# A change to a kernel

A Trainium2 kernel in raw Bass. Each change is traced through the code before it is run; then its result is given, and at the end why.

## The inputs

From the reference program:

~~~python
D_MODEL = 1024
BATCH = 1
SEQ = 256
DEPTH = 2
DEC_BATCH = 8
DEC_SEQ = 16
PAST_LEN = 512
CHUNK = 64
QBLK = 128
N_MIXERS = 2
N_MLA = (DEPTH + 1) // 2
N_RET = DEPTH // 2
MLA_HEADS = D_MODEL // 128
QK_NOPE = 128
QK_ROPE = 64
V_HEAD = 128
Q_LORA = 3 * D_MODEL // 8
KV_LORA = D_MODEL // 4
MLA_SCALE = (QK_NOPE + QK_ROPE) ** -0.5
RET_HEADS = 4
RET_DK = D_MODEL // RET_HEADS
RET_DV = 2 * D_MODEL // RET_HEADS
FFN_DIM = 256 * ((8 * D_MODEL // 3 + 255) // 256)
EPS = 1e-6
ROPE_THETA = 10000.0
kernel_name = 'mla_retention_macaron_stream_step'
_drawn_inputs = setup_inputs
def setup_inputs(seed: int = 0) -> dict:
    key = jax.random.key(seed)
    ks = iter(jax.random.split(key, 40))
    D, F = D_MODEL, FFN_DIM
    def nrm(shape, scale=1.0):
        return jax.random.normal(next(ks), shape, jnp.float32) * scale
    def gain(shape):
        return 1.0 + 0.01 * jax.random.normal(next(ks), shape, jnp.float32)
    return {
        'x_prompt': nrm((BATCH, SEQ, D)),
        'x_sample': nrm((DEC_BATCH, DEC_SEQ, D)),
        'cache_ckv': nrm((N_MLA, DEC_BATCH, PAST_LEN, KV_LORA)),
        'cache_kpe': nrm((N_MLA, DEC_BATCH, PAST_LEN, QK_ROPE)),
        'state_ret': nrm((N_RET, DEC_BATCH, RET_HEADS, RET_DK, RET_DV)),
        'norm_ffn1': gain((DEPTH, D)),
        'w_ffn1_gate': nrm((DEPTH, D, F), D ** -0.5),
        'w_ffn1_up': nrm((DEPTH, D, F), D ** -0.5),
        'w_ffn1_down': nrm((DEPTH, F, D), F ** -0.5),
        'norm_mix': gain((DEPTH, D)),
        'w_dq': nrm((N_MLA, D, Q_LORA), D ** -0.5),
        'q_norm': gain((N_MLA, Q_LORA)),
        'w_uq': nrm((N_MLA, Q_LORA, MLA_HEADS * (QK_NOPE + QK_ROPE)), Q_LORA ** -0.5),
        'w_dkv': nrm((N_MLA, D, KV_LORA + QK_ROPE), D ** -0.5),
        'kv_norm': gain((N_MLA, KV_LORA)),
        'w_uk': nrm((N_MLA, KV_LORA, MLA_HEADS, QK_NOPE), KV_LORA ** -0.5),
        'w_uv': nrm((N_MLA, KV_LORA, MLA_HEADS, V_HEAD), KV_LORA ** -0.5),
        'w_o_mla': nrm((N_MLA, MLA_HEADS * V_HEAD, D), (MLA_HEADS * V_HEAD) ** -0.5),
        'w_ret_in': nrm((N_RET, D, 2 * RET_HEADS * RET_DK + 2 * RET_HEADS * RET_DV), D ** -0.5),
        'ret_gn': gain((N_RET, RET_HEADS * RET_DV)),
        'w_ret_out': nrm((N_RET, RET_HEADS * RET_DV, D), (RET_HEADS * RET_DV) ** -0.5),
        'norm_ffn2': gain((DEPTH, D)),
        'w_ffn2_gate': nrm((DEPTH, D, F), D ** -0.5),
        'w_ffn2_up': nrm((DEPTH, D, F), D ** -0.5),
        'w_ffn2_down': nrm((DEPTH, F, D), F ** -0.5),
        'norm_final': gain((D,)),
    }
def setup_inputs(seed=0):
    import zlib
    import numpy as np
    out = dict(_drawn_inputs(seed))
    spreads = {}
    factors = {'norm_ffn1': 6.905,
     'norm_mix': 3.635,
     'q_norm': 8.0,
     'kv_norm': 5.83,
     'ret_gn': 64.0,
     'norm_ffn2': 21.911,
     'norm_final': 31.365}
    for name, (base, spread) in spreads.items():
        noise = np.random.default_rng([zlib.crc32(name.encode()), seed]).standard_normal(out[name].shape)
        drawn = base * np.exp(spread * noise) if base else spread * noise
        out[name] = jnp.asarray(drawn.astype(out[name].dtype))
    for name, factor in factors.items():
        out[name] = (out[name] * factor).astype(out[name].dtype)
    return out
~~~

## The kernel

This version passes the check below. Parts that the changes do not touch are left out, as marked.

~~~python
from contextlib import ExitStack
import concourse.bass as bass
import numpy as np
from concourse import mybir
from concourse.alu_op_type import AluOpType as ALU
F32 = mybir.dt.float32
F32R = mybir.dt.float32r
ACT = mybir.ActivationFunctionType
AX = mybir.AxisListType
P = 128
D_MODEL, SEQ, DEPTH, DEC_BATCH, DEC_SEQ, PAST_LEN = 1024, 256, 2, 8, 16, 512
CHUNK, QBLK = 64, 128
MLA_HEADS, NOPE, ROPE, Q_LORA, KV_LORA = D_MODEL // 128, 128, 64, 3 * D_MODEL // 8, D_MODEL // 4
MLA_SCALE = (NOPE + ROPE) ** -0.5
RET_HEADS = 4
RET_DK, RET_DV = D_MODEL // RET_HEADS, 2 * D_MODEL // RET_HEADS
# ... lines 17 to 19 left out
T = SEQ + DEC_BATCH * DEC_SEQ
TT = T // P
# ... lines 22 to 24 left out
KV = KV_LORA // P
# ... lines 26 to 37 left out
def stream_kernel(nc, a, out):
    ctx = ExitStack()
    with ctx:
        def sb(name, shape, dt=F32, where=ctx):
            return where.enter_context(nc.sbuf_tensor(name, shape, dt))
# ... lines 43 to 48 left out
        def sem(name):
            if name not in sems:
                sems[name] = ctx.enter_context(nc.semaphore(name))
            return sems[name]
        X = sb("X", [P, KD, T])
        XH = sb("XH", [P, KD, T], F32R)
        XL = sb("XL", [P, KD, T], F32R)
        RAW = sb("RAW", [P, 2, SLOT])
# ... lines 57 to 59 left out
        ident = sb("ident", [P, P])
# ... lines 61 to 65 left out
        bank = [ctx.enter_context(nc.psum_tensor(f"bank{i}", [P, 512], F32)) for i in range(8)]
        gate_ps, up_ps, down_ps, norm_ps, misc_ps = bank[0:2], bank[2:4], bank[4:6], bank[6], bank[7]
# ... lines 68 to 80 left out
        def load(sp, c, s, pieces):
            if not (isinstance(c, int) and c < 2):
                sp.wait_ge(lo_done, c - 1)
            for (lo, hi), src in pieces:
                dst = RAW[:, s, lo:hi].rearrange("p (k n) -> p k n", n=src.shape[2])
# ... lines 86 to 143 left out
        def gain_rows(name, li):
            src = a[name][li] if li is not None else a[name]
            return src.rearrange("(k p) -> k p", p=P)
        def start_sp(sp, ffn):
# ... lines 148 to 157 left out
            for name, li in GAINS[1:]:
                src = gain_rows(name, li)
# ... lines 160 to 208 left out
        class Ffn:
# ... lines 210 to 240 left out
            def pe(self, pe):
                def gate_pair(i, first):
                    for j in (0, 1):
                        s = (self.c0 + j) % 2
                        pe.wait_ge(lo_done, self.c0 + j + 2 * i + 1)
                        for part, ps in ((0, gate_ps[j]), (1, up_ps[j])):
                            if not first:
                                pe.wait_ge(self.act_done if part else self.scaled, 2 * i + (self.n0 + j - 1))
                            def w(W, k):
                                at = (part * KD + k) * P
# ... lines 251 to 282 left out
            def act(self, act):
                def gate_pair(i, widths):
                    for j in (0, 1):
# ... lines 286 to 290 left out
                        act.activation(tile(AH, n), au[:, j, :], ACT.Copy).then_inc(self.ah_done, 1)
# ... lines 292 to 316 left out
            def dve(self, dve):
                def gate_pair(i, widths):
                    for j in (0, 1):
# ... lines 320 to 323 left out
                        dve.tensor_tensor(gs[:, j, :], gate_ps[j][:, 0:T], rsb[:, 0:T], ALU.mult).then_inc(self.scaled, 1)
                        dve.wait_ge(self.silu_scaled, n + (self.n0 + 1))
                        dve.wait_ge(multiplied, c + 1)
                        dve.tensor_tensor(au[:, j, :], up_ps[j][:, 0:T], si[:, j, :], ALU.mult).then_inc(self.act_done, 1)
# ... lines 328 to 359 left out
            def pool(self, pool):
                pool.wait_ge(sem("rs"), self.s + 1)
                with pool.Fori(0, KF // 2) as i:
                    for j in (0, 1):
                        pool.wait_ge(self.silu_done, 2 * i + (self.n0 + j + 1))
                        pool.tensor_tensor(si[:, j, :], si[:, j, :], rsb[:, 0:T], ALU.mult).then_inc(self.silu_scaled, 1)
                norm_sums_pool(pool, self.s + 1)
        TOKEN_COLUMNS = slice(T, T + TT)
        def gain_y(act, m):
            act.wait_ge(sem(f"x_ready{N_NORMS - 1}"), m + 1)
            act.activation(gs[:, m % 2, :], X[:, m, :], ACT.Copy, scale=gain(FINAL_GAIN + m)).then_inc(sem("y_gained"), 1)
        def turn_y(pe, m, slot):
# ... lines 372 to 374 left out
            for t in range(TT):
                mm = pe.transpose(gate_ps[slot][:, t * P:(t + 1) * P], gs[:, slot, t * P:(t + 1) * P], ident[:, :])
            mm.then_inc(sem("y_turned"), 1)
        def take_y(act, m):
            act.wait_ge(sem("y_turned"), m + 1)
            act.activation(ytok[:, :, m * P:(m + 1) * P],
                           gate_ps[m % 2][:, 0:T].rearrange("p (t n) -> p t n", n=P), ACT.Copy).then_inc(sem("y_taken"), 1)
# ... lines 382 to 384 left out
        def end_act(act):
# ... lines 386 to 388 left out
            act.activation(ytok[:, 1, :], ytok[:, 1, :], ACT.Copy, scale=rsb[:, T + 1:T + 2]).then_inc(sem("y_done1"), 1)
        def end_dve(dve):
# ... lines 391 to 393 left out
            for t in (0, 2):
                dve.tensor_scalar(ytok[:, t, :], ytok[:, t, :], rsb[:, T + t:T + t + 1], None, ALU.mult).then_inc(sem("y_done0"), 1)
        def end_sp(sp):
            for t in range(TT):
                sp.wait_ge(sem(f"y_done{t % 2}"), t // 2 + 1)
                dst = out["y_prompt"][0, t * P:(t + 1) * P, :] if t < SEQ // P else \
                    out["y_sample"].rearrange("b s d -> (b s) d")
                sp.dma_start(dst, ytok[:, t, :]).then_inc(sem("stored"), 16)
        NP = SEQ // QBLK
        SC = NP * (NP + 1) // 2 * QBLK
        NC = PAST_LEN // P
# ... lines 405 to 423 stand in the diff
                cqh = sb("cqh", [P, KQ, T], F32R, r1)
                cql = sb("cql", [P, KQ, T], F32R, r1)
                ckv = sb("ckv", [P, KV, T], F32, r1)
                pe_raw = sb("pe_raw", [P, T], F32, r1)
                pe_cos = sb("pe_cos", [P, T], F32, r1)
                pe_sin = sb("pe_sin", [P, T], F32, r1)
                rq = sb("rq", [P, T], F32, r1)
                rkv = sb("rkv", [P, T], F32, r1)
                acc_q = sb("acc_q", [P, T], F32, r1)
                acc_kv = sb("acc_kv", [P, T], F32, r1)
            with ExitStack() as r2:
# ... lines 435 to 449 stand in the diff
            def __init__(self, s, c0, next_widths):
                self.s, self.c0 = s, c0
                self.widths = [SLOT] * 3 + [KQ * UQ] * 4 + [SLOT] * (KD // 2) + list(next_widths)
            def look_act(self, act, q):
                c = self.c0 + q + 2
# ... lines 455 to 459 left out
            def sp(self, sp):
# ... lines 461 to 474 left out
                sp.dma_start(wuk[:, :, :], a["w_uk"][0].rearrange("(k p) h n -> p k (h n)", p=P)).then_inc(sem("wuk_in"), 16)
# ... lines 476 to 480 left out
            def sp_attention(self, sp):
                sp.wait_ge(multiplied, self.c0 + 7)
                sp.wait_ge(sem("m_rope"), 3 + 3 * 4)
                for b in range(DEC_BATCH):
                    if b == NCB:
                        for t in range(TT):
                            sp.wait_ge(sem("m_tok"), t + 1)
                            for o, n, lo, hi in (("ckv", KV_LORA, 0, KV_LORA), ("kpe", ROPE, KV_LORA, LR)):
                                if t < SEQ // P:
                                    dst = out[f"new_{o}_prompt"][0, 0, t * P:(t + 1) * P, :]
                                else:
                                    dst = out[f"new_{o}_sample"][0].rearrange("b s d -> (b s) d")
                                sp.dma_start(dst, tok[:, t, lo:hi]).then_inc(sem("stored"), 16)
                    if b >= NCB:
                        sp.wait_ge(sem("m_olat"), b - NCB + 1)
                    sp.dma_start(cc[:, b % NCB, :, :],
                                 a["cache_ckv"][0, b].rearrange("(p k) d -> p k d", k=NC)).then_inc(sem(f"cc_in{b % NCB}"), 16)
                    sp.dma_start(cp[:, b % NCB, :, :],
                                 a["cache_kpe"][0, b].rearrange("(p k) d -> p k d", k=NC)).then_inc(sem(f"cc_in{b % NCB}"), 16)
            def pe(self, pe):
# ... lines 501 to 519 left out
                def q_sum():
                    pe.wait_ge(sem("m_acc_q"), KQ)
                    pe.matmul(norm_ps[:, 0:T], ones[:, :], acc_q[:, :], start=True, stop=True).then_inc(sem("m_ssq"), 1)
                pe.wait_ge(sem("m_proj"), 2)
                projection(2, KD, XH, XL, two, False, q_sum)
                def rotate(n):
# ... lines 526 to 530 left out
                    pe.matmul(misc_ps[:, 0:T], rot, pe_raw[:, :], start=True, stop=True).then_inc(sem("m_turned"), 1)
                for g in range(4):
                    q, s = 3 + g, (c0 + 3 + g) % 2
                    pe.wait_ge(lo_done, c0 + q + 1)
                    for part in range(3):
# ... lines 536 to 542 left out
                        if part == 1 and g == 0:
                            pe.wait_ge(sem("m_acc_kv"), KV)
                            pe.wait_ge(sem("m_var_q"), 1)
                            pe.matmul(norm_ps[:, 0:T], ones[:, :], acc_kv[:, :], start=True, stop=True).then_inc(sem("m_sskv"), 1)
# ... lines 547 to 554 left out
                for g in range(KD // 2):
# ... lines 556 to 560 left out
                    for part, ps in enumerate((gate_ps[g % 2], up_ps[g % 2])):
                        def w(W, k):
                            return two(W[:, s, :], part, k)
                        for k in range(KD):
                            if g == 0 and part == 0:
                                pe.wait_ge(sem("m_ol"), MLA_HEADS + k // 4 + 1)
# ... lines 567 to 574 left out
            def pe_prompt(self, pe):
# ... lines 576 to 585 left out
                pe.wait_ge(sem("m_ckvT"), KV)
# ... lines 587 to 595 left out
                for t in range(TT):
# ... lines 597 to 604 left out
                    pe.transpose(ps[:, KV_LORA:KV_LORA + P], kpT[:, t * P:(t + 1) * P], ident[:, :]).then_inc(sem("m_tok_turned"), 1)
# ... lines 606 to 614 left out
                def scores(h):
                    pe.wait_ge(sem("m_kn"), h + 1)
                    if h == 0:
                        pe.wait_ge(sem("m_rope"), 3 + 3 * 4)
                    if h >= 2:
                        pe.wait_ge(sem("m_exp"), 2 * (h - 1))
                    ps = up_ps[h % 2]
                    at = 0
                    for blk in range(NP):
                        n, q0 = (blk + 1) * QBLK, blk * QBLK
                        pe.matmul(ps[:, at:at + n], qn[:, h, q0:q0 + QBLK], kn[:, h % 2, 0:n], start=True, stop=False)
                        mm = pe.matmul(ps[:, at:at + n], qp[:, h, q0:q0 + QBLK], kpT[:, 0:n], start=False, stop=True)
                        at += n
                    mm.then_inc(sem("m_scores"), 1)
                def turn(h):
                    pe.wait_ge(sem("m_pr"), 2 * (h + 1))
                    if h < 2:
                        pe.wait_ge(sem("m_tok"), TT)
                    if h >= 2:
                        pe.wait_ge(sem("m_prT"), h - 1)
                    for i in range(SC // P):
                        mm = pe.transpose(down_ps[h % 2][:, i * P:(i + 1) * P], pr[:, h % 2, i * P:(i + 1) * P], ident[:, :])
                    mm.then_inc(sem("m_prTurned"), 1)
                def mix(h):
                    ps = (norm_ps, misc_ps)[h % 2]
                    pe.wait_ge(sem("m_prT"), h + 1)
                    if h < 2:
                        pe.wait_ge(sem("m_val_out"), 4)
                    if h >= 2:
                        pe.wait_ge(sem("m_ol"), h - 1)
                    at = 0
                    for blk in range(NP):
                        for k in range(blk + 1):
                            mm = pe.matmul(ps[:, blk * QBLK:(blk + 1) * QBLK], val[:, k, h * P:(h + 1) * P],
                                           prT[:, h % 2, at:at + P], start=(k == 0), stop=(k == blk))
                            at += P
                    mm.then_inc(sem("m_mixed"), 1)
                def sample_queries(i):
# ... lines 653 to 737 stand in the diff
                        h = 4 * i + e
                        for t in range(KV):
                            mm = pe.matmul(ps[:, e * P:(e + 1) * P], wuv[:, t, h * P:(h + 1) * P], lat[:, t, :, h, :],
                                           start=(t == 0), stop=(t == KV - 1))
                    mm.then_inc(sem("m_vout"), 1)
            def act(self, act):
                for q in range(3):
# ... lines 745 to 748 left out
                    for t in ((0, 1), (2,), ())[q]:
                        act.wait_ge(sem("m_proj"), t + 1)
                        act.activation(cqh[:, t, :], cq[:, t, :], ACT.Copy, scale=gain(Q_GAIN + t)).then_inc(sem("m_cqh"), 1)
# ... lines 752 to 756 left out
                for i, ps in enumerate((gate_ps[0], gate_ps[1], up_ps[0], up_ps[1])):
                    act.wait_ge(sem("m_wukT"), i + 1)
                    act.activation(wukT[:, 2 * i:2 * i + 2, :].rearrange("p h n -> p (h n)"), ps[:, :], ACT.Copy).then_inc(sem("m_wukT_out"), 1)
                act.wait_ge(sem("m_rope"), 3 + 3 * 4)
                for i, ps in enumerate((down_ps[0], down_ps[1], norm_ps, misc_ps)):
                    act.wait_ge(sem("m_val"), i + 1)
                    act.activation(val[:, i // 2, (i % 2) * 512:(i % 2 + 1) * 512], ps[:, :], ACT.Copy).then_inc(sem("m_val_out"), 1)
                for t in range(TT):
                    act.wait_ge(sem("m_tok_turned"), t + 1)
                    act.activation(tok[:, t, :], down_ps[t % 2][:, 0:LR], ACT.Copy).then_inc(sem("m_tok"), 1)
                def sample_queries(i):
                    act.wait_ge(sem("m_qlat"), i + 1)
                    ps = (gate_ps[0], gate_ps[1], up_ps[0], up_ps[1])[i]
                    for t in range(KV):
# ... lines 771 to 780 stand in the diff
                            act.wait_ge(sem("m_scores"), i - 1)
                        act.activation(kn[:, i % 2, :], gate_ps[i % 2][:, 0:SEQ], ACT.Copy).then_inc(sem("m_kn"), 1)
                    h = i - 3
# ... lines 784 to 789 stand in the diff
                        if h >= 2:
                            act.wait_ge(sem("m_mixed"), h - 1)
                        act.activation(prT[:, h % 2, :], down_ps[h % 2][:, 0:SC], ACT.Copy).then_inc(sem("m_prT"), 1)
                    h = i - 1
                    if 0 <= h < MLA_HEADS:
                        act.wait_ge(sem("m_negmax"), h + 1)
                        if h >= 2:
                            act.wait_ge(sem("m_prTurned"), h - 1)
                        at = 0
                        for blk in range(NP):
                            n = (blk + 1) * QBLK
                            act.activation(pr[:, h % 2, at:at + n], up_ps[h % 2][:, at:at + n], ACT.Exp,
# ... lines 802 to 832 stand in the diff
                                   ACT.Copy).then_inc(sem("m_oh"), 1)
                for q in range(7, 6 + KD // 2):
                    self.look_act(act, q)
                act.wait_ge(sem("stored"), 16 * 2 * TT)
                act.wait_ge(multiplied, self.c0 + self.N_CHUNKS)
# ... lines 838 to 841 left out
            def dve(self, dve):
# ... lines 843 to 845 left out
                def root(ss, name, n):
                    dve.wait_ge(sem(ss), 1)
                    dve.tensor_scalar(var[:, 0:T], norm_ps[:, 0:T], 1.0 / n, EPS, ALU.mult, ALU.add).then_inc(sem(name), 1)
                    dve.wait_ge(sem(name), 1)
                    dve.reciprocal(var[:, 0:T], var[:, 0:T]).then_inc(sem(name), 1)
                for q in range(3):
                    for part in range(2):
# ... lines 853 to 856 left out
                        dve.tensor_tensor(targets[t], (gate_ps, up_ps)[part][q % 2][:, 0:T], rsb[:, 0:T], ALU.mult)\
                           .then_inc(sem("m_proj"), 1)
                    self.look_dve(dve, q)
                    for t in ((0, 1), (2,), ())[q]:
                        dve.wait_ge(sem("m_cqh"), t + 1)
                        dve.scalar_tensor_tensor(cql[:, t, :], cq[:, t, :], gain(Q_GAIN + t), cqh[:, t, :].bitcast(F32),
                                                 ALU.mult, ALU.subtract).then_inc(sem("m_cql"), 1)
                def turned_by_sin(n):
# ... lines 865 to 869 left out
                    dve.tensor_tensor(pe_sin[:, :], misc_ps[:, 0:T], msin, ALU.mult).then_inc(sem("m_turn_read"), 1)
                turned_by_sin(0)
                dve.wait_ge(sem("m_rq"), 1)
                for g in range(4):
                    q = 3 + g
                    for part in range(3):
# ... lines 876 to 878 left out
                        dst = qn[:, 2 * g + part, :] if part < 2 else pe_raw[:, :]
                        dve.tensor_tensor(dst, (gate_ps, up_ps, down_ps)[part][q % 2][:, 0:T], rq[:, :], ALU.mult)\
# ... lines 881 to 885 left out
                    turned_by_sin(g + 1)
                    if g >= 2:
                        self.look_dve(dve, q)
                    if g == 1:
                        dve.wait_ge(sem("m_rkv"), 1)
# ... lines 891 to 898 stand in the diff
                                          ALU.subtract).then_inc(sem("m_ol"), 1)
                    h = i - 1
                    if 0 <= h < MLA_HEADS:
                        dve.wait_ge(sem("m_scores"), h + 1)
                        at = 0
                        for blk in range(NP):
                            n = (blk + 1) * QBLK
                            dve.tensor_reduce(stat[:, h % 2, blk:blk + 1], up_ps[h % 2][:, at:at + n], AX.X, ALU.max)\
                               .then_inc(sem("m_max"), 1)
                            at += n
                        dve.wait_ge(sem("m_max"), 2 * (h + 1))
                        dve.tensor_scalar(stat[:, h % 2, 2:4], stat[:, h % 2, 0:2], -MLA_SCALE, None, ALU.mult)\
                           .then_inc(sem("m_negmax"), 1)
                        dve.wait_ge(sem("m_exp"), 2 * (h + 1))
                        dve.reciprocal(stat[:, h % 2, 6:8], stat[:, h % 2, 4:6]).then_inc(sem("m_inv"), 1)
                        dve.wait_ge(sem("m_inv"), h + 1)
                        at = 0
                        for blk in range(NP):
                            n = (blk + 1) * QBLK
# ... lines 918 to 952 stand in the diff
                                      XH[:, 4 * i:4 * i + 4, SEQ:T].bitcast(F32), ALU.subtract).then_inc(sem("m_ol"), 1)
                for g in range(KD // 2):
                    for part in range(2):
                        m = 2 * g + part
                        dve.wait_ge(*((multiplied, c0 + 7 + g + 1) if part else (sem("m_o_part0"), g + 1)))
                        dve.tensor_tensor(X[:, m, :], X[:, m, :], (gate_ps, up_ps)[part][g % 2][:, 0:T], ALU.add)\
# ... lines 959 to 961 left out
                dve.wait_ge(sem("stored"), 16 * 2 * TT)
# ... lines 963 to 966 left out
            def pool(self, pool):
                pool.wait_ge(multiplied, self.c0)
                pool.wait_ge(sem("acc"), KD * (self.s + 1))
                pool.memset(qp[ROPE:P, :, :], 0.0).then_inc(sem("m_mask"), 1)
                pool.memset(kpT[ROPE:P, :], 0.0).then_inc(sem("m_mask"), 1)
                for blk in range(NP):
                    row, q0 = MASK_ROW[blk], blk * QBLK
                    pool.wait_ge(sem("m_mask"), 2 + 2 * blk)
                    pool.memset(qp[row:row + 1, :, q0:q0 + CHUNK], 1.0).then_inc(sem("m_mask"), 1)
                    pool.wait_ge(sem("m_mask"), 3 + 2 * blk)
                    pool.memset(kpT[row:row + 1, q0 + CHUNK:q0 + QBLK], -1e30).then_inc(sem("m_mask"), 1)
                pool.wait_ge(sem("m_mask"), 2 + 2 * NP)
                for name, src, n, total, ready in (("q", cq, KQ, acc_q, 0), ("kv", ckv, KV, acc_kv, KQ)):
                    for t in range(n):
# ... lines 981 to 983 left out
                        dst = sq[:, 0, :] if t else total[:, :]
                        pool.tensor_tensor(dst, src[:, t, :], src[:, t, :], ALU.mult)\
                            .then_inc(sem(f"m_sq_{name}" if t else f"m_acc_{name}"), 1)
                        if t:
                            pool.wait_ge(sem(f"m_sq_{name}"), t)
                            pool.tensor_tensor(total[:, :], total[:, :], sq[:, 0, :], ALU.add).then_inc(sem(f"m_acc_{name}"), 1)
                for n in range(5):
                    outs = [(0, qp[0:ROPE, 2 * n - 2, :]), (ROPE, qp[0:ROPE, 2 * n - 1, :])] if n else [(ROPE, kpT[0:ROPE, :])]
# ... lines 992 to 996 left out
                    pool.tensor_tensor(pe_cos[:, :], pe_raw[:, :], mcos, ALU.mult).then_inc(sem("m_rope"), 1)
                    pool.wait_ge(sem("m_rope"), 3 * n + 1)
                    pool.wait_ge(sem("m_turn_read"), n + 1)
                    for lo, dst in outs:
# ... lines 1001 to 1014 stand in the diff
        PAIR = 2 * DEC_SEQ
        PAIRS = DEC_BATCH // 2
        N_NEW = D * (DEC_BATCH + 1)
        HC = 4 * P + P + 8
        DECAY, XI, ZETA = slice(0, 4 * P), slice(4 * P, 5 * P), 5 * P
        G16 = ZETA + 4
        with ExitStack() as r:
# ... lines 1022 to 1028 left out
            vh = sb("vh", [P, TT, HV], F32R, r)
            vl = sb("vl", [P, TT, HV], F32R, r)
# ... lines 1031 to 1035 left out
            qz = sb("qz", [P, D, DEC_BATCH * PAIR], F32, r)
            st = sb("st", [P, DEC_BATCH, D, HV], F32, r)
            nsp = sb("nsp", [P, D, HV], F32, r)
            on = sb("on", [P, TT, HV], F32, r)
# ... lines 1040 to 1043 left out
        class Retention:
# ... lines 1045 to 1066 left out
            def sp(self, sp):
# ... lines 1068 to 1084 left out
                def load_states(h, of):
                    for b in of:
                        sp.dma_start(st[:, b, :, :], head_of(a["state_ret"][0, b], h)).then_inc(self.st_in[b % 2], 16)
                def store_states(h, group):
                    for b in self.ORDER[3 * group:3 * group + 3]:
                        sp.wait_ge(sem("r_ns"), N_NEW * h + (2 * PAIRS * (b % 2) + PAIRS + b // 2 + 1))
                        sp.dma_start(head_of(out["new_state_sample"][0, b], h), st[:, b, :, :]).then_inc(self.stored[group], 16)
# ... lines 1092 to 1145 left out
            def pe_head(self, pe, h):
# ... lines 1147 to 1168 left out
                for t, ps in enumerate(self.TURNED_K):
                    for d in range(D):
                        at = (t % 2 * D + d) * P
# ... lines 1172 to 1188 left out
                pe.wait_ge(sem("r_vl"), TT * h + TT)
# ... lines 1190 to 1199 left out
                def new_states(part):
# ... lines 1201 to 1205 left out
                    if part == 0:
                        pe.wait_ge(sem("r_kl"), 4 * h + 4)
                        pe.wait_ge(sem("r_on"), TT * h + 1)
# ... lines 1209 to 1224 left out
                def turn(e):
                    for t in range(TT):
                        mm = pe.transpose(self.TURNED_O[e][:, t * P:(t + 1) * P], on[:, t, e * P:(e + 1) * P], ident[:, :])
                    mm.then_inc(sem("r_o_turned"), 1)
# ... lines 1229 to 1485 left out
def constants():
# ... lines 1487 to 1492 left out
    turn, half = np.zeros((P, P), f), ROPE // 2
# ... lines 1494 to 1500 left out
    scale = RET_DK ** -0.5
# ... lines 1502 to 1504 left out
    for g in lg:
        prompt = np.where(i >= p, np.exp(g * np.maximum(i - p, 0)), 0.0) * scale
        mine = (p // DEC_SEQ == j // DEC_SEQ) & (j % DEC_SEQ >= s)
        sample = np.where(mine, np.exp(g * np.maximum(j % DEC_SEQ - s, 0)), 0.0) * scale
# ... lines 1509 to 1536 left out
~~~

## The check

Each version is built for the chip and then run in the instruction-level simulator with its race detector on. The run must end, and the outputs must be finite and agree with the reference within bounds. A version can fail by a data race, a semaphore race, a deadlock, NaN or inf, wrong values, a read of memory that it has not written, or a refusal by the build. The simulator fills memory that was never written with NaN and refuses most reads of bytes that still belong to an earlier tile. The race detector takes semaphore waits and drains, with what follows from them, as order. Queue order serves between TensorE's matmuls and transposes, except in the row-tile case below; on another engine it does not order a compute instruction's write after an earlier compute instruction's read, whatever the distance. It also counts as data races, when nothing orders them, two engines on one PSUM bank and 32-partition quadrant, reads included; two matmuls from different row tiles of one tiling mode into one bank and quadrant; and two Pool instructions in which different Q7 cores both read or both write the same 16 partitions, the cores being counted from each operand's start partition. A wait on an engine's compute instruction covers its earlier compute instructions. Most reads of SBUF or PSUM bytes last written under another tensor's name are refused, padding included.

## Change 1, to the kernel above

~~~diff
--- before.py
+++ after.py
@@ -405,19 +405,26 @@
         HQ = MLA_HEADS * DEC_SEQ
         PAST, NEW = slice(0, PAST_LEN), slice(PAST_LEN, PAST_LEN + P)
         LR = KV_LORA + ROPE
+        HP = PAST_LEN // 2
+        KW = HP + DEC_SEQ
+        CACHE_ORDER = tuple(range(0, NC, 2)) + tuple(range(1, NC, 2))
         MASK_ROW = (ROPE, ROPE + 32)
         with ExitStack() as r:
             mtab = sb("mtab", [P, P + 2 * T], F32, r)
             rot, mcos, msin = mtab[:, 0:P], mtab[:, P:P + T], mtab[:, P + T:P + 2 * T]
-            qn = sb("qn", [P, MLA_HEADS, T], F32, r)
+            shared = sb("shared", [P, MLA_HEADS * T + KV * D_MODEL], F32, r)
+            qn = shared[:, 0:MLA_HEADS * T].rearrange("p (h n) -> p h n", h=MLA_HEADS)
+            wuk = shared[:, MLA_HEADS * T:].rearrange("p (k n) -> p k n", k=KV)
+            n_kt, n_ps = 2 * (KV + 1) * 2 * KW, 2 * (PAST_LEN + P)
+            kt = shared[:, 0:n_kt].rearrange("p (s t n) -> p s t n", s=2, t=KV + 1)
+            ps_ = shared[:, n_kt:n_kt + n_ps].rearrange("p (s n) -> p s n", s=2)
             qp = sb("qp", [P, MLA_HEADS, T], F32, r)
-            ckvT = sb("ckvT", [P, KV, T], F32, r)
-            kpT = sb("kpT", [P, T], F32, r)
+            kall = sb("kall", [P, KV + 1, T], F32, r)
+            ckvT, kpT = kall[:, 0:KV, :], kall[:, KV, :]
             tok = sb("tok", [P, TT, LR], F32, r)
-            wuk = sb("wuk", [P, KV, D_MODEL], F32, r)
             wuv = sb("wuv", [P, KV, D_MODEL], F32, r)
             wukT = sb("wukT", [P, MLA_HEADS, KV_LORA], F32, r)
-            qps = sb("qps", [ROPE, DEC_BATCH, MLA_HEADS, DEC_SEQ], F32, r)
+            qps = sb("qps", [P, 2, DEC_BATCH, MLA_HEADS, DEC_SEQ], F32, r)
             lat = sb("lat", [P, KV, DEC_BATCH, MLA_HEADS, DEC_SEQ], F32, r)
             with ExitStack() as r1:
                 cq = sb("cq", [P, KQ, T], F32, r1)
@@ -435,15 +442,13 @@
                 NCB = 4
                 cc = sb("cc", [P, NCB, NC, KV_LORA], F32, r2)
                 cp = sb("cp", [P, NCB, NC, ROPE], F32, r2)
-                stat = sb("stat", [P, 2, 8], F32, r2)
+                stat = sb("stat", [P, 2, 10], F32, r2)
                 with ExitStack() as r3:
                     val = sb("val", [P, NP, D_MODEL], F32, r3)
                     kn = sb("kn", [P, 2, SEQ], F32, r3)
                     pr = sb("pr", [P, 2, SC], F32, r3)
                     prT = sb("prT", [P, 2, SC], F32, r3)
                 with ExitStack() as r3:
-                    kt = sb("kt", [P, 2, KV + 1, PAST_LEN], F32, r3)
-                    ps_ = sb("ps_", [P, 2, PAST_LEN + P], F32, r3)
                     psT = sb("psT", [P, 2, PAST_LEN + P], F32, r3)
         class Mla:
             N_CHUNKS = 7 + KD // 2
@@ -653,85 +658,102 @@
                     ps = (gate_ps[0], gate_ps[1], up_ps[0], up_ps[1])[i]
                     if i == 0:
                         pe.wait_ge(sem("m_kn"), MLA_HEADS)
-                    if i == 2:
-                        pe.wait_ge(sem("m_exp"), 2 * MLA_HEADS)
+                    if i >= 2:
+                        pe.wait_ge(sem("m_exp"), 2 * (MLA_HEADS - 3 + i))
                     for t in range(KV):
                         for e in range(2):
                             h = 2 * i + e
                             mm = pe.matmul(ps[:, (t * 2 + e) * P:(t * 2 + e + 1) * P], wukT[:, h, t * P:(t + 1) * P],
                                            qn[:, h, SEQ:T], start=True, stop=True)
                     mm.then_inc(sem("m_qlat"), 1)
-                for i in range(MLA_HEADS + 3):
+                for i in range(MLA_HEADS + 2):
                     if i < MLA_HEADS:
                         keys(i)
-                    elif i > MLA_HEADS:
-                        sample_queries(2 * (i - MLA_HEADS - 1))
-                        sample_queries(2 * (i - MLA_HEADS - 1) + 1)
+                    if i == MLA_HEADS:
+                        sample_queries(0)
+                        sample_queries(1)
                     if 0 <= i - 3:
                         mix(i - 3)
                     if 0 <= i - 1 < MLA_HEADS:
                         scores(i - 1)
+                    if i == MLA_HEADS + 1:
+                        sample_queries(2)
                     if 0 <= i - 2 < MLA_HEADS:
                         turn(i - 2)
+                sample_queries(3)
+                self.pe_turn_cache(pe, 0)
+                mix(MLA_HEADS - 1)
+            SA, SB = (up_ps[1], down_ps[1]), (down_ps[0], norm_ps)
+            def pe_turn_cache(self, pe, b):
+                pe.wait_ge(sem(f"cc_in{b % NCB}"), 32 * (b // NCB + 1))
+                for t, ps in enumerate(gate_ps):
+                    if b == 0:
+                        pe.wait_ge(sem("m_lat"), KV * (t + 1))
+                    else:
+                        pe.wait_ge(sem("m_kt_act"), 2 * b - 1 + t)
+                    for i, k in enumerate(CACHE_ORDER):
+                        mm = pe.transpose(ps[:, i * P:(i + 1) * P], cc[:, b % NCB, k, t * P:(t + 1) * P], ident[:, :])
+                    mm.then_inc(sem("m_cturned"), 1)
+                if b == 0:
+                    pe.wait_ge(sem("m_lat"), 3 * KV)
+                else:
+                    pe.wait_ge(sem("m_kt_dve"), b)
+                if b >= 2:
+                    pe.wait_ge(sem("m_psT"), 2 * b - 3)
+                for k in range(NC // 2):
+                    pair = cp[:, b % NCB, 2 * k:2 * k + 2, :].rearrange("p k d -> p (k d)")
+                    mm = pe.transpose(up_ps[0][:, k * P:(k + 1) * P], pair, ident[:, :])
+                mm.then_inc(sem("m_cturned"), 1)
             def pe_sample(self, pe):
-                def turn_cache(b):
-                    pe.wait_ge(sem(f"cc_in{b % NCB}"), 32 * (b // NCB + 1))
-                    if b == 0:
-                        pe.wait_ge(sem("m_lat"), 4 * KV)
-                    if b >= 1:
-                        pe.wait_ge(sem("m_kt_act"), 2 * b)
-                        pe.wait_ge(sem("m_kt_dve"), b)
-                    for t, ps in enumerate((gate_ps[0], gate_ps[1], up_ps[0])):
-                        for k in range(NC):
-                            if t < KV:
-                                mm = pe.transpose(ps[:, k * P:(k + 1) * P], cc[:, b % NCB, k, t * P:(t + 1) * P], ident[:, :])
-                            else:
-                                mm = pe.transpose(ps[0:ROPE, k * P:(k + 1) * P], cp[:, b % NCB, k, :], ident[:, :])
-                        mm.then_inc(sem("m_cturned"), 1)
                 def scores(b):
                     pe.wait_ge(sem("m_kt_act"), 2 * (b + 1))
                     pe.wait_ge(sem("m_kt_dve"), b + 1)
+                    pe.wait_ge(sem("m_kt_new"), b + 1)
                     if b == 0:
-                        pe.wait_ge(sem("m_qps"), 1)
-                        pe.wait_ge(sem("m_prT"), MLA_HEADS)
-                    if b >= 1:
-                        pe.wait_ge(sem("m_sexp"), 2 * b)
-                    new = slice(SEQ + b * DEC_SEQ, SEQ + (b + 1) * DEC_SEQ)
-                    for ps, n, ks in ((up_ps[1], PAST_LEN, [kt[:, b % 2, 0, :], kt[:, b % 2, 1, :], kt[0:ROPE, b % 2, 2, :]]),
-                                      (down_ps[0], DEC_SEQ, [ckvT[:, 0, new], ckvT[:, 1, new], kpT[0:ROPE, new]])):
-                        qs = [x.rearrange("p h q -> p (h q)") for x in (lat[:, 0, b, :, :], lat[:, 1, b, :, :], qps[:, b, :, :])]
-                        for i in range(3):
-                            mm = pe.matmul(ps[:, 0:n], qs[i], ks[i], start=(i == 0), stop=(i == 2))
+                        pe.wait_ge(sem("m_qps"), 3)
+                        pe.wait_ge(sem("m_lat"), 4 * KV)
+                    if b == 1:
+                        pe.wait_ge(sem("m_ol"), MLA_HEADS - 1)
+                    if b >= 2:
+                        pe.wait_ge(sem("m_sexp"), 3 * (b - 1))
+                    qs = [x.rearrange("p h q -> p (h q)") for x in (lat[:, 0, b, :, :], lat[:, 1, b, :, :],
+                                                                    qps[:, 0, b, :, :], qps[:, 1, b, :, :])]
+                    for i, t in ((0, 0), (1, 1), (2, KV)):
+                        mm = pe.matmul(self.SA[b % 2][:, 0:KW], qs[i], kt[:, b % 2, t, 0:KW], start=(i == 0), stop=(i == 2))
+                    mm.then_inc(sem("m_sscores"), 1)
+                    for i, t in ((0, 0), (1, 1), (3, KV)):
+                        past = kt[:, b % 2, t, KW:KW + HP] if t < KV else kt[:, b % 2, t, 0:HP]
+                        mm = pe.matmul(self.SB[b % 2][:, 0:HP], qs[i], past, start=(i == 0), stop=(i == 3))
                     mm.then_inc(sem("m_sscores"), 1)
                 def turn(b):
                     pe.wait_ge(sem("m_ps"), b + 1)
                     if b == 0:
                         pe.wait_ge(sem("m_ol"), MLA_HEADS)
-                    if b >= 1:
-                        pe.wait_ge(sem("m_psT"), 2 * b)
-                    for k in range(NC + 1):
-                        ps = down_ps[1][:, k * P:(k + 1) * P] if k < NC else norm_ps[:, 0:P]
-                        mm = pe.transpose(ps, ps_[:, b % 2, k * P:(k + 1) * P], ident[:, :])
+                    else:
+                        pe.wait_ge(sem("m_olat"), b)
+                    pe.wait_ge(sem("m_kt_dve"), min(b + 2, DEC_BATCH))
+                    pe.transpose(up_ps[0][:, HP:HP + P], ps_[:, b % 2, NEW], ident[:, :]).then_inc(sem("m_psTurned"), 1)
+                    for k in range(NC):
+                        mm = pe.transpose(misc_ps[:, k * P:(k + 1) * P], ps_[:, b % 2, k * P:(k + 1) * P], ident[:, :])
                     mm.then_inc(sem("m_psTurned"), 1)
                 def mix(b):
                     pe.wait_ge(sem("m_psT"), 2 * (b + 1))
-                    if b >= 1:
-                        pe.wait_ge(sem("m_olat"), b)
                     for t in range(KV):
                         for k in range(NC + 1):
-                            lhs = cc[:, b % NCB, k, t * P:(t + 1) * P] if k < NC else tok[:, TT - 1, t * P:(t + 1) * P]
+                            lhs = cc[:, b % NCB, CACHE_ORDER[k], t * P:(t + 1) * P] if k < NC else tok[:, TT - 1, t * P:(t + 1) * P]
                             mm = pe.matmul(misc_ps[:, t * P:(t + 1) * P], lhs, psT[:, b % 2, k * P:(k + 1) * P],
                                            start=(k == 0), stop=(k == NC))
                     mm.then_inc(sem("m_smixed"), 1)
-                for i in range(DEC_BATCH + 2):
-                    if i >= 2:
-                        turn(i - 2)
-                    if 0 <= i - 1 < DEC_BATCH:
-                        scores(i - 1)
-                    if i < DEC_BATCH:
-                        turn_cache(i)
-                    if i >= 2:
-                        mix(i - 2)
+                self.pe_turn_cache(pe, 1)
+                scores(0)
+                for b in range(1, DEC_BATCH):
+                    scores(b)
+                    turn(b - 1)
+                    if b + 1 < DEC_BATCH:
+                        self.pe_turn_cache(pe, b + 1)
+                    mix(b - 1)
+                turn(DEC_BATCH - 1)
+                mix(DEC_BATCH - 1)
                 pe.wait_ge(sem("m_olat"), DEC_BATCH)
                 for i, ps in enumerate(down_ps):
                     for e in range(4):
@@ -771,10 +793,17 @@
                         act.activation(lat[:, t, :, 2 * i:2 * i + 2, :].rearrange("p b e q -> p e b q"),
                                        ps[:, t * 2 * P:(t + 1) * 2 * P].rearrange("p (e b q) -> p e b q", e=2, b=DEC_BATCH),
                                        ACT.Copy).then_inc(sem("m_lat"), 1)
+                def turned_cache(b):
+                    for t in range(KV):
+                        act.wait_ge(sem("m_cturned"), 3 * b + t + 1)
+                        if b >= 2:
+                            act.wait_ge(sem("m_sscores"), 2 * (b - 1))
+                        act.activation(kt[:, b % 2, t, :].rearrange("p (c n) -> p c n", c=2)[:, :, 0:HP],
+                                       gate_ps[t][:, :].rearrange("p (c n) -> p c n", c=2), ACT.Copy).then_inc(sem("m_kt_act"), 1)
                 for i in range(MLA_HEADS + 3):
                     if i == MLA_HEADS + 2:
-                        for j in range(4):
-                            sample_queries(j)
+                        sample_queries(3)
+                        turned_cache(0)
                     if i < MLA_HEADS:
                         act.wait_ge(sem("m_keys"), i + 1)
                         if i >= 2:
@@ -784,6 +813,9 @@
                     if h >= 0:
                         act.wait_ge(sem("m_mixed"), h + 1)
                         act.activation(XH[:, h, 0:SEQ], (norm_ps, misc_ps)[h % 2][:, 0:SEQ], ACT.Copy).then_inc(sem("m_oh"), 1)
+                    if i == MLA_HEADS + 1:
+                        for j in range(3):
+                            sample_queries(j)
                     h = i - 2
                     if 0 <= h < MLA_HEADS:
                         act.wait_ge(sem("m_prTurned"), h + 1)
@@ -802,31 +834,28 @@
                                            bias=stat[:, h % 2, 2 + blk:3 + blk], scale=MLA_SCALE,
                                            accum_out=stat[:, h % 2, 4 + blk:5 + blk]).then_inc(sem("m_exp"), 1)
                             at += n
-                for i in range(DEC_BATCH + 2):
-                    b = i - 2
-                    if 0 <= b < DEC_BATCH:
-                        act.wait_ge(sem("m_psTurned"), b + 1)
-                        if b >= 2:
-                            act.wait_ge(sem("m_smixed"), b - 1)
-                        act.activation(psT[:, b % 2, PAST], down_ps[1][:, :], ACT.Copy).then_inc(sem("m_psT"), 1)
-                        act.activation(psT[:, b % 2, NEW], norm_ps[:, 0:P], ACT.Copy).then_inc(sem("m_psT"), 1)
-                    b = i - 1
-                    if 0 <= b < DEC_BATCH:
-                        act.wait_ge(sem("m_snegmax"), b + 1)
-                        act.wait_ge(sem("m_zero"), b + 1)
-                        act.activation(ps_[:, b % 2, PAST], up_ps[1][:, :], ACT.Exp, bias=stat[:, b % 2, 2:3], scale=MLA_SCALE,
-                                       accum_out=stat[:, b % 2, 4:5]).then_inc(sem("m_sexp"), 1)
-                        at = PAST_LEN + b * DEC_SEQ
-                        act.activation(ps_[:, b % 2, at:at + DEC_SEQ], down_ps[0][:, 0:DEC_SEQ], ACT.Exp,
-                                       bias=stat[:, b % 2, 2:3], scale=MLA_SCALE,
-                                       accum_out=stat[:, b % 2, 5:6]).then_inc(sem("m_sexp"), 1)
-                    b = i
-                    if b < DEC_BATCH:
-                        for t in range(KV):
-                            act.wait_ge(sem("m_cturned"), 3 * b + t + 1)
-                            if b >= 2:
-                                act.wait_ge(sem("m_sscores"), b - 1)
-                            act.activation(kt[:, b % 2, t, :], gate_ps[t][:, :], ACT.Copy).then_inc(sem("m_kt_act"), 1)
+                turned_cache(1)
+                def turned_probs(b):
+                    act.wait_ge(sem("m_psTurned"), 2 * b + 1)
+                    if b >= 2:
+                        act.wait_ge(sem("m_smixed"), b - 1)
+                    act.activation(psT[:, b % 2, NEW], up_ps[0][:, HP:HP + P], ACT.Copy).then_inc(sem("m_psT"), 1)
+                    act.wait_ge(sem("m_psTurned"), 2 * b + 2)
+                    act.activation(psT[:, b % 2, PAST], misc_ps[:, :], ACT.Copy).then_inc(sem("m_psT"), 1)
+                for b in range(DEC_BATCH):
+                    if b >= 1:
+                        turned_probs(b - 1)
+                        if b + 1 < DEC_BATCH:
+                            turned_cache(b + 1)
+                    act.wait_ge(sem("m_snegmax"), b + 1)
+                    act.wait_ge(sem("m_zero"), b + 1)
+                    sa, sb_ = self.SA[b % 2], self.SB[b % 2]
+                    new = PAST_LEN + b * DEC_SEQ
+                    for j, (dst, src) in enumerate(((slice(0, HP), sa[:, 0:HP]), (slice(HP, PAST_LEN), sb_[:, 0:HP]),
+                                                    (slice(new, new + DEC_SEQ), sa[:, HP:KW]))):
+                        act.activation(ps_[:, b % 2, dst], src, ACT.Exp, bias=stat[:, b % 2, 2:3], scale=MLA_SCALE,
+                                       accum_out=stat[:, b % 2, 4 + j:5 + j]).then_inc(sem("m_sexp"), 1)
+                turned_probs(DEC_BATCH - 1)
                 for i in range(2):
                     act.wait_ge(sem("m_vout"), i + 1)
                     act.activation(XH[:, 4 * i:4 * i + 4, SEQ:T], down_ps[i][:, :].rearrange("p (h n) -> p h n", h=4),
@@ -891,8 +920,20 @@
                         for t in range(KV):
                             dve.scalar_tensor_tensor(ckvT[:, t, :], ckv[:, t, :], gain(KV_GAIN + t), rkv[:, :],
                                                      ALU.mult, ALU.mult).then_inc(sem("m_ckvT"), 1)
+                def turned_cache(b):
+                    dve.wait_ge(sem("m_cturned"), 3 * b + 3)
+                    if b >= 2:
+                        dve.wait_ge(sem("m_sscores"), 2 * (b - 1))
+                    dve.tensor_copy(kt[:, b % 2, KV, 0:HP], up_ps[0][:, 0:HP]).then_inc(sem("m_kt_dve"), 1)
+                def mixed(b):
+                    dve.wait_ge(sem("m_smixed"), b + 1)
+                    dve.tensor_copy(lat[:, :, b, :, :].rearrange("p t h q -> p t (h q)"),
+                                    misc_ps[:, 0:KV * P].rearrange("p (t n) -> p t n", t=KV))\
+                       .then_inc(sem("m_olat"), 1)
                 for i in range(MLA_HEADS + 3):
                     h = i - 3
+                    if i == MLA_HEADS + 2:
+                        turned_cache(0)
                     if h >= 0:
                         dve.wait_ge(sem("m_oh"), h + 1)
                         dve.tensor_tensor(XL[:, h, 0:SEQ], (norm_ps, misc_ps)[h % 2][:, 0:SEQ], XH[:, h, 0:SEQ].bitcast(F32),
@@ -918,35 +959,27 @@
                             dve.tensor_scalar(pr[:, h % 2, at:at + n], pr[:, h % 2, at:at + n], stat[:, h % 2, 6 + blk:7 + blk],
                                               None, ALU.mult).then_inc(sem("m_pr"), 1)
                             at += n
-                for i in range(DEC_BATCH + 2):
-                    b = i - 1
-                    if 0 <= b < DEC_BATCH:
-                        st = stat[:, b % 2, :]
-                        dve.wait_ge(sem("m_sscores"), b + 1)
-                        dve.tensor_reduce(st[:, 0:1], up_ps[1][:, :], AX.X, ALU.max).then_inc(sem("m_smax"), 1)
-                        dve.tensor_reduce(st[:, 1:2], down_ps[0][:, 0:DEC_SEQ], AX.X, ALU.max).then_inc(sem("m_smax"), 1)
-                        dve.wait_ge(sem("m_smax"), 3 * b + 2)
-                        dve.tensor_tensor(st[:, 3:4], st[:, 0:1], st[:, 1:2], ALU.max).then_inc(sem("m_smax"), 1)
-                        dve.wait_ge(sem("m_smax"), 3 * b + 3)
-                        dve.tensor_scalar(st[:, 2:3], st[:, 3:4], -MLA_SCALE, None, ALU.mult).then_inc(sem("m_snegmax"), 1)
-                        dve.wait_ge(sem("m_sexp"), 2 * (b + 1))
-                        dve.tensor_tensor(st[:, 6:7], st[:, 4:5], st[:, 5:6], ALU.add).then_inc(sem("m_sinv"), 1)
-                        dve.wait_ge(sem("m_sinv"), 2 * b + 1)
-                        dve.reciprocal(st[:, 7:8], st[:, 6:7]).then_inc(sem("m_sinv"), 1)
-                        dve.wait_ge(sem("m_sinv"), 2 * b + 2)
-                        dve.tensor_scalar(ps_[:, b % 2, :], ps_[:, b % 2, :], st[:, 7:8], None, ALU.mult).then_inc(sem("m_ps"), 1)
-                    b = i
-                    if b < DEC_BATCH:
-                        dve.wait_ge(sem("m_cturned"), 3 * b + 3)
-                        if b >= 2:
-                            dve.wait_ge(sem("m_sscores"), b - 1)
-                        dve.tensor_copy(kt[0:ROPE, b % 2, KV, :], up_ps[0][0:ROPE, :]).then_inc(sem("m_kt_dve"), 1)
-                    b = i - 2
-                    if b >= 0:
-                        dve.wait_ge(sem("m_smixed"), b + 1)
-                        dve.tensor_copy(lat[:, :, b, :, :].rearrange("p t h q -> p t (h q)"),
-                                        misc_ps[:, 0:KV * P].rearrange("p (t n) -> p t n", t=KV))\
-                           .then_inc(sem("m_olat"), 1)
+                turned_cache(1)
+                for b in range(DEC_BATCH):
+                    st = stat[:, b % 2, :]
+                    for j, (ps, n) in enumerate(((self.SA[b % 2], KW), (self.SB[b % 2], HP))):
+                        dve.wait_ge(sem("m_sscores"), 2 * b + 1 + j)
+                        dve.tensor_reduce(st[:, j:j + 1], ps[:, 0:n], AX.X, ALU.max).then_inc(sem("m_smax"), 1)
+                    dve.wait_ge(sem("m_smax"), 3 * b + 2)
+                    dve.tensor_tensor(st[:, 3:4], st[:, 0:1], st[:, 1:2], ALU.max).then_inc(sem("m_smax"), 1)
+                    dve.wait_ge(sem("m_smax"), 3 * b + 3)
+                    dve.tensor_scalar(st[:, 2:3], st[:, 3:4], -MLA_SCALE, None, ALU.mult).then_inc(sem("m_snegmax"), 1)
+                    if 2 <= b + 1 < DEC_BATCH:
+                        turned_cache(b + 1)
+                    dve.wait_ge(sem("m_sexp"), 3 * (b + 1))
+                    dve.tensor_reduce(st[:, 7:8], st[:, 4:7], AX.X, ALU.add).then_inc(sem("m_sinv"), 1)
+                    dve.wait_ge(sem("m_sinv"), 2 * b + 1)
+                    dve.reciprocal(st[:, 8:9], st[:, 7:8]).then_inc(sem("m_sinv"), 1)
+                    dve.wait_ge(sem("m_sinv"), 2 * b + 2)
+                    dve.tensor_scalar(ps_[:, b % 2, :], ps_[:, b % 2, :], st[:, 8:9], None, ALU.mult).then_inc(sem("m_ps"), 1)
+                    if b >= 1:
+                        mixed(b - 1)
+                mixed(DEC_BATCH - 1)
                 for i in range(2):
                     dve.wait_ge(sem("m_oh"), MLA_HEADS + i + 1)
                     dve.tensor_tensor(XL[:, 4 * i:4 * i + 4, SEQ:T], down_ps[i][:, :].rearrange("p (h n) -> p h n", h=4),
@@ -1001,14 +1034,23 @@
                         pool.tensor_tensor(dst, pe_cos[lo:lo + ROPE, :], pe_sin[lo:lo + ROPE, :], ALU.add)\
                             .then_inc(sem("m_rope"), 1 if len(outs) == 2 else 2)
                 pool.wait_ge(sem("m_rope"), 3 + 3 * 4)
-                pool.tensor_copy(qps[:, :, :, :], qp[0:ROPE, :, SEQ:T].rearrange("p h (b q) -> p b h q", b=DEC_BATCH))\
-                    .then_inc(sem("m_qps"), 1)
+                sample = qp[:, :, SEQ:T].rearrange("p h (b q) -> p b h q", b=DEC_BATCH)
+                pool.memset(qps[0:ROPE, 1, :, :, :], 0.0).then_inc(sem("m_qps"), 1)
+                pool.tensor_copy(qps[:, 0, :, :, :], sample).then_inc(sem("m_qps"), 1)
+                pool.wait_ge(sem("m_qps"), 2)
+                pool.tensor_copy(qps[ROPE:P, 1, :, :, :], sample[0:ROPE]).then_inc(sem("m_qps"), 1)
                 for b in range(DEC_BATCH):
                     if b == 0:
-                        pool.wait_ge(sem("m_prT"), MLA_HEADS)
-                        pool.wait_ge(sem("m_ol"), MLA_HEADS)
+                        pool.wait_ge(sem("m_qps"), 3)
+                        pool.wait_ge(sem("m_qlat"), 4)
+                    else:
+                        pool.wait_ge(sem("m_zero"), b)
                     if b >= 2:
-                        pool.wait_ge(sem("m_psTurned"), b - 1)
+                        pool.wait_ge(sem("m_sscores"), 2 * (b - 1))
+                    new = slice(SEQ + b * DEC_SEQ, SEQ + (b + 1) * DEC_SEQ)
+                    pool.tensor_copy(kt[:, b % 2, :, HP:KW], kall[:, :, new]).then_inc(sem("m_kt_new"), 1)
+                    if b >= 2:
+                        pool.wait_ge(sem("m_psTurned"), 2 * (b - 1))
                     pool.memset(ps_[:, b % 2, NEW], 0.0).then_inc(sem("m_zero"), 1)
                 norm_sums_pool(pool, self.s + 1)
         HV, E, D = RET_DV, RET_DV // P, RET_DK // P
~~~

### Trace

1. Diff in order.
 - Buffers: `shared` holds `qn`, `wuk`, `kt`, `ps_`; `kall` holds `ckvT`, `kpT`; `qps` grows to 128 partitions with 2 planes; `stat` goes to 10 columns; only `psT` stays in the second r3.
 - PE: sample_queries(0..2) move earlier; new `pe_turn_cache`; scores split over `SA`/`SB`; `turn` uses up_ps[0] and misc_ps.
 - ACT: `turned_cache`, `turned_probs`, three exps per b.
 - DVE: `turned_cache`, `mixed`, two maxima, a sum by reduce.
 - Pool: two `qps` planes, `m_kt_new` copies, `m_zero` memsets.

2. Sizes. `shared` is 8*384 + 2*1024 = 5120 floats. `n_kt` = 2*3*2*272 = 3264 and `n_ps` = 1280, so the aliases end at 4544. `qn` is 0:3072, `wuk` 3072:5120, `kt` 0:3264, `ps_` 3264:4544. For space, `qps` adds 1024 floats to r. The r2 peak was 4096+1024+16+5632 = 10768 and is now 4096+1024+20+4096 = 9236, so the sum falls by 508 floats. No growth.

3. Does any `kt` or `ps_` write precede the last `qn`/`wuk` read? The last `qn` read is sample_queries(3) on PE, and the `wuk` reads (keys) are earlier. ACT's first `kt` write waits `m_cturned` 1, DVE's waits 3, both from transposes after sample_queries(3). Pool waits `m_qlat` 4 before its copy and its memset. All bytes carry the name `shared`, so the name rule is met. `psT` (1280 floats) lies inside old `val` (2048); ACT writes it after `m_psTurned` 1, which follows mix(7) on PE. Ordered.

4. Layout. `CACHE_ORDER` = (0,2,1,3). gate_ps columns 0:256 hold k = 0,2 and 256:512 hold k = 1,3; ACT puts them at `kt` 0:256 and 272:528. The cp pairs transpose to rows 0:64 even k and rows 64:128 odd k, with columns pair 0 then pair 1, i.e. even (0,2) and odd (1,3). Scores A uses `qps` plane 0, B uses plane 1 with `0:HP` of row KV, and `KW:KW+HP` = 272:528 of the rows t < KV. mix takes `cc[..., CACHE_ORDER[k], ...]`. All agree.

5. Are the unused rows of `qps` really zero? Plane 0 copies all 128 rows of `qp` columns SEQ:T. Rows 64:128 were memset to 0 and the mask rows are set only at columns 0:64 and 128:192, below 256. Plane 1 rows 0:64 are memset. `kpT` rows 64:128 are zero past 256 as well. `kt` row KV is written on all 128 partitions at 0:256 (DVE) and 256:272 (Pool). No NaN source.

6. Pool cores. `qps[ROPE:P, 1]` from `sample[0:ROPE]` has operands starting at 64 and 0, and the Trainium skill's GPSIMD page says consecutive Pool instructions do not hold the cores together. `pool.wait_ge(sem("m_qps"), 2)` precedes it, `m_qps` 3 follows it, and the rope adds before are covered by `m_rope` 15. Closed. Partition counts match at 64.

7. Prompt tail on PE. i=8: sample_queries(0),(1) write gate_ps after `m_kn` 8. i=9: mix(6), sample_queries(2) on up_ps[0] after `m_exp` 14, meaning heads 0..6, the last even head being 6; then turn(7). Then sample_queries(3) after `m_exp` 16, the cache 0 turn and mix(7). ACT i=9 takes `m_mixed` 7, then `m_qlat` 1..3, then `m_prTurned` 8; PE supplies `m_qlat` 1 and 2 at i=8 and the others in that order at i=9. ACT i=10 takes `m_qlat` 4, `m_cturned` 1,2, `m_mixed` 8, again in PE order. The cache turn waits `m_lat` 2, 4, 6, all produced at ACT i=9. No cycle.

8. Is up_ps[0] shared safely between DVE (0:256) and ACT (256:384)? turn(b) waits `m_kt_dve` min(b+2, 8): for turn(0) it is 2, and cache 1 is already turned. The next cp turn, b+2, waits `m_psT` 2(b+2)-3 = 2b+1, which is the NEW copy of b. ACT then reads only after DVE is done, and DVE only after ACT. The bank never has two engines at once.

9. Score banks. scores(0): up_ps[1] after `m_lat` 8, which on ACT also covers the last prT read of down_ps[0] and down_ps[1] (i=9). scores(1): norm_ps after `m_ol` 7, the last even head 6. For b >= 2, `m_sexp` 3(b-1) means the exps of b-2 are done, hence the maxima too. misc_ps: turn(0) after `m_ol` 8; turn(b) after `m_olat` b; mix(b) after `m_psT` 2b+2. Each bank is released.

10. Slot reuse in `kt`: ACT, DVE and Pool all wait `m_sscores` 2(b-1), i.e. both halves of b-2. `ps_`: the memset waits `m_psTurned` 2(b-1); ACT's exps follow turned_probs(b-2), which waited the same count; `m_zero` b+1 orders the exp into the zeroed strip. cc slot: SP waits `m_olat` b-3 after mix(b-4). All consistent.

11. Does the steady loop hang? b=1: scores(1) needs `m_kt_act` 4, `m_kt_dve` 2, `m_kt_new` 2, all available after the prologues. turn(0) needs `m_ps` 1; the cache 2 turn needs `m_psT` 1 from ACT's turned_probs(0). ACT then copies cache 2 before exp(1); DVE copies cache 2 before waiting `m_sexp` 6; no ring. turn(1) at b=2 needs `m_olat` 1, given by mixed(0) at the end of DVE b=1. b=3: the cache 4 turn needs cc_in0 at 64, SP needing `m_olat` 1. Last: turn(7) needs `m_olat` 7 from DVE b=7, `m_kt_dve` 8 and `m_ps` 8; then `m_psT` 16. It ends.

12. `stat` on DVE: columns 4:7 are all written by ACT's `4 + j`; the sum goes to column 7 behind the `m_sexp` wait, the reciprocal to 8 behind an `m_sinv` wait. A rewrite of column 8 at b follows `m_sscores` 2b+1, and PE issued scores(b) after turn(b-2), which waited `m_ps`. The prompt's columns 6:8 are released through `m_pr` 16 and turn(7). The widening by 4 floats shifts val within old r1 bytes only; the waits on the lines around the r1 reads are partly left out.

13. Pool's read of `ckvT` through `kall`: PE waited `m_ckvT` before `m_qlat` 4, so DVE's writes are ordered. vout writes down_ps after `m_olat` 8, past all exps and maxima. Operands are fp32, N = 272 fits one bank, and no Pool operand is in PSUM.

14. Weighing. No fault remains on the printed lines. The riskiest new access is the three-way sharing of up_ps[0], closed by `pe.wait_ge(sem("m_kt_dve"), min(b + 2, DEC_BATCH))` with `pe.wait_ge(sem("m_psT"), 2 * b - 3)`. Left-out loads into the moved `wuk` are the residual doubt. The forecast is a pass.

Verdict before the run: it passes the check (chance of passing: 84 in 100).

### Result

The version passed the check. It also gave the right result on a Trainium2 chip.

## Why change 1 passed

A near version failed with a data race:

~~~text
RaceCondition: Serialization hazard (Pool instruction with Q7 core 4 writing SBUF partitions 64-79 then Pool instruction with Q7 core 0 writing SBUF partitions 64-79): the earlier instruction is Pool instruction #80 and engine Pool is only synchronized with Pool instructions through #78 when the current instruction issues; two Q7 cores both reading, or both writing, the same 16 SBUF partitions at the same time can corrupt data and hang the Pool engine (seen on trn2 hardware). Make the Pool engine wait for the earlier instruction's completion before it issues the current one.
Earlier instruction:
[cut]
~~~

From that version to this one:

~~~diff
--- before.py
+++ after.py
@@ -1038,7 +1038,9 @@
                 pool.memset(qps[0:ROPE, 1, :, :, :], 0.0).then_inc(sem("m_qps"), 1)
                 pool.tensor_copy(qps[:, 0, :, :, :], sample).then_inc(sem("m_qps"), 1)
+                pool.wait_ge(sem("m_qps"), 2)
                 pool.tensor_copy(qps[ROPE:P, 1, :, :, :], sample[0:ROPE]).then_inc(sem("m_qps"), 1)
                 for b in range(DEC_BATCH):
                     if b == 0:
+                        pool.wait_ge(sem("m_qps"), 3)
                         pool.wait_ge(sem("m_qlat"), 4)
                     else:
~~~

The place most easily broken is the Pool triple that fills `qps`. `pool.tensor_copy(qps[:, 0, :, :, :], sample)` starts at partition 0, so core 4 writes partitions 64-79. `pool.tensor_copy(qps[ROPE:P, 1, :, :, :], sample[0:ROPE])` starts at 64, so core 0 writes those same partitions. The bytes differ (plane 0 and plane 1), but the rule turns on which cores write the 16 partitions, not on the bytes. That rule comes from the check and the message, with cores counted from each operand's start. The GPSIMD page adds that consecutive Pool instructions do not hold the cores together.

`pool.wait_ge(sem("m_qps"), 2)` makes the first copy complete before the second issues. The near version lacks it, and its message has core 4, then core 0, writing 64-79; of the two pairs that the added waits order, only this one runs core 4 and then core 0, so #80 is the plane 0 copy. That it is synchronized only through #78 also fits, since the memset of `qps` stands between the `m_rope` wait and that copy.

The other added line, `pool.wait_ge(sem("m_qps"), 3)`, orders the shifted copy before `pool.tensor_copy(kt[:, b % 2, :, HP:KW], ...)`, which starts at 0 again: core 0, then core 4, on 64-79. A version lacking only that line is not run.

The trace in hindsight. Step 6 decided it: it named the operands starting at 64 and 0 and both waits on `m_qps`.

Step 12 is false where it says the widening "shifts val within old r1 bytes only". The printed r1 sizes total 6912 floats; `val` starts at 4096+1024+20 = 5140 and ends at 7188, so with tensors laid end to end it runs 276 floats past r1.

Step 14 speaks of left-out loads into `wuk`, but `sp.dma_start(wuk[:, :, :], ...)`, which fills all of it, is printed; only the lines around it are left out. Step 12's remark on waits around the r1 reads rested on left-out lines too. The pass shows no race there in the simulator; the right chip result agrees but does not by itself prove the ordering.

To carry over. When a change adds a Pool instruction whose output starts at another partition than its neighbours' outputs, map the cores from each start and look for a completion wait on both sides, even where the bytes are disjoint.
